# A change to a kernel

A Trainium2 kernel in Tile. Each change is traced through the code before it is run; then its result is given, and at the end why.

## The inputs

From the reference program:

~~~python
D_MODEL = 1024
BATCH = 1
SEQ = 256
DEPTH = 2
HEAD_DIM = 64
N_Q_HEADS = 8
N_KV_HEADS = 2
GROUP = N_Q_HEADS // N_KV_HEADS
WINDOW = 128
ATTN_BLOCK = WINDOW
Q_WIDTH = N_Q_HEADS * HEAD_DIM
KV_WIDTH = N_KV_HEADS * HEAD_DIM
NUM_BUCKETS = 32
MAX_DISTANCE = 128
CONV_CHANNELS = D_MODEL // 2
CONV_WIDTH = 31
EVEN_IN = Q_WIDTH + 2 * KV_WIDTH + 2 * CONV_CHANNELS
EVEN_CAT = Q_WIDTH + CONV_CHANNELS
LRU_WIDTH = D_MODEL
LRU_HEADS = 8
LRU_BLOCK = LRU_WIDTH // LRU_HEADS
LRU_CONV_WIDTH = 4
RG_LRU_C = 8.0
D_FF = 2816
RMS_EPS = 1e-6
LN_EPS = 1e-5
NEG_INF = -1e30
N_EVEN = (DEPTH + 1) // 2
N_ODD = DEPTH // 2
CHUNK = 64
Q_BLOCK = 128
SB_HEADS = 4
MLA_HEADS = 8
MLA_Q_RANK = 256
MLA_KV_RANK = 128
MLA_NOPE = 64
MLA_ROPE = 32
MLA_V = 64
ROPE_THETA = 10000.0
CK_HEADS = 4
CK_LEFT_CHUNKS = 8
REL_CLIP = 128
D_SB = SB_HEADS * HEAD_DIM
D_MLA = MLA_HEADS * MLA_V
D_CK = CK_HEADS * HEAD_DIM
D_MIX = D_SB + D_MLA + D_CK
IN_COLS = sum(IN_SIZES)
N_EXPERTS = 8
TOP_K = 2
def setup_inputs(seed=0):
    out = dict(first_inputs(seed))
    for name, value in second_inputs(seed + 1).items():
        if name != "x":
            out[name + "_2"] = value
    return out
def setup_inputs(seed=0):
    import zlib
    import numpy as np
    out = dict(_drawn_inputs(seed))
    spreads = {}
    factors = {'norm_ffn1': 2.808,
     'norm_mix': 2.686,
     'norm_ffn2': 3.775,
     'attn_sinks': 5.114,
     'conv_ln_g': 3.293,
     'conv_ln_b': 3.085,
     'gate_a_b': 8.0,
     'gate_x_b': 8.0,
     'mla_q_norm_2': 3.516,
     'mla_q_qknorm_2': 3.322,
     'mla_k_qknorm_2': 3.283,
     'ck_q_qknorm_2': 3.94,
     'ck_k_qknorm_2': 6.697}
    for name, (base, spread) in spreads.items():
        noise = np.random.default_rng([zlib.crc32(name.encode()), seed]).standard_normal(out[name].shape)
        drawn = base * np.exp(spread * noise) if base else spread * noise
        out[name] = jnp.asarray(drawn.astype(out[name].dtype))
    for name, factor in factors.items():
        out[name] = (out[name] * factor).astype(out[name].dtype)
    return out
~~~

## The kernel

This version passes the check below. Parts that the changes do not touch are left out, as marked.

~~~python
from contextlib import ExitStack
import numpy as np
import concourse.bass as bass
import concourse.tile as tile
from concourse import mybir
F32 = mybir.dt.float32
F32R = mybir.dt.float32r
I32 = mybir.dt.int32
AF = mybir.ActivationFunctionType
OP = mybir.AluOpType
AX = mybir.AxisListType
D = 1024
# ... lines 13 to 48 left out
ROW = {"f10": 0, "f11": 1, "mx0": 2, "mx1": 3, "f20": 4, "f21": 5, "fin": 6, "go0": 7, "go1": 8, "cq0": 9, "cq1": 10}
COLS = {}
def _cols(parts):
    at = 0
    out = []
    for nm, v in parts:
# ... lines 55 to 57 left out
    return np.concatenate(out, axis=1)
def _tap(w):
    return w.T.reshape(-1, 128, w.shape[0]).transpose(1, 0, 2).reshape(128, -1)
def pack(inp):
    a = {}
    a["x"] = inp["x"][0]
    for nm, f, l in FFNS:
        a[nm] = _pack_ffn(inp[f + "_wg"][l], inp[f + "_wu"][l], inp[f + "_wd"][l])
    w = inp["even_w_in"][0]
    q = w[:, :512].reshape(D, 2, 4, 64).transpose(0, 2, 1, 3).reshape(D, 512)
    w = np.concatenate([w[:, 768:1024], w[:, 1280:1536], w[:, 1024:1280], w[:, 1536:1792], q, w[:, 512:768]], axis=1)
# ... lines 69 to 71 left out
    a["sinks"] = inp["attn_sinks"]
    w = inp["odd_w_in"][0]
    w = np.concatenate([w[:, 1024:], w[:, :1024]], axis=1)
    a["ow_in"] = _pack_in(w, [(c * 512, c * 512 + 512) for c in range(4)])
    g = np.stack([inp["gate_a_w"][0], inp["gate_x_w"][0]])
    a["ogate"] = g.transpose(2, 0, 1, 3).reshape(-1)
    a["ow_out"] = _pack_out(inp["odd_w_out"][0])
    z96 = lambda v: np.concatenate([v, np.zeros(32, v.dtype)])[:, None]
# ... lines 80 to 86 left out
    for l in range(2):
        parts += [
            (f"qk_q{l}", z96(inp["mla_q_qknorm_2"][l])), (f"qk_k{l}", z96(inp["mla_k_qknorm_2"][l])),
            (f"ck_q{l}", np.tile(inp["ck_q_qknorm_2"][l], 2)[:, None]),
            (f"ck_k{l}", np.tile(inp["ck_k_qknorm_2"][l], 2)[:, None]),
        ]
    parts.append(("ada_b", inp["ada_b_2"].reshape(96, 128).T))
    parts.append(("ng", np.stack([inp["norm_mix_2"], inp["norm_ffn_2"]], axis=1).reshape(32, 128).T))
    r = inp["moe_router_2"][0]
    parts.append(("router", r.reshape(8, 128, 8).transpose(1, 0, 2).reshape(128, 64)))
    a["cols"] = _cols(parts)
    pad = lambda *v: np.concatenate([*v, np.zeros(D - sum(len(t) for t in v), np.float32)])[None]
    a["rows"] = np.concatenate(
        [inp["norm_ffn1"], inp["norm_mix"], inp["norm_ffn2"], inp["norm_final"][None], inp["group_out_norm_2"],
         pad(inp["mla_q_norm_2"][0], inp["mla_kv_norm_2"][0]), pad(inp["mla_q_norm_2"][1], inp["mla_kv_norm_2"][1])])
    w = inp["ada_w_2"].reshape(2, 4, 2, 128, 6, D).transpose(0, 4, 1, 3, 2, 5)
    a["ada_w"] = w.reshape(-1)
    cut = np.cumsum([0, 256, 256, 256, 256, 128, 32, 256, 256, 256])
# ... lines 105 to 111 stand in the diff
        a[f"w_q{l}"] = _blk(w, 0, 2, 0, 768)
        w = inp["w_kv_up_2"][l].reshape(128, 8, 2, 64).transpose(0, 2, 1, 3).reshape(128, 1024)
        a[f"w_kv{l}"] = _blk(w, 0, 1, 0, 1024)
        a[f"w_out{l}"] = _pack_out(inp["w_out_2"][l])
    b = inp["ck_rel_bias_2"][:, [0, 2, 1, 3], ::-1]
    a["ck_b"] = b.reshape(8, 257)
    a["dense"] = _pack_ffn(inp["ffn_w_gate_2"][0], inp["ffn_w_up_2"][0], inp["ffn_w_down_2"][0])
    a["moe"] = np.stack([_pack_ffn(inp["moe_w_gate_2"][0, e], inp["moe_w_up_2"][0, e], inp["moe_w_down_2"][0, e])
                         for e in range(8)])
    a["pos"] = inp["positions_2"].reshape(2, 128).T
    p = np.arange(128)
    e = np.arange(8)
    c = np.zeros((128, 1064), np.float32)
    c[:, 0:128] = p[:, None] == p[None]
    c[:, 128:256] = p[:, None] == 127 - p[None]
    c[:, 256:384] = p[:, None] < p[None]
    c[:, 384:512] = -(p[:, None] >= p[None]).astype(np.float32)
    c[:, 512:640] = np.where(p[:, None] < p[None], 0, NEG)
    c[:, 640:768] = p[None] + 1
    c[:, 768:800] = np.tile((10000.0 ** (-np.arange(0, 32, 2) / 32)).astype(np.float32), 2)[None]
# ... lines 132 to 135 left out
    dist = 255 - np.arange(384)
    d = np.clip(dist, 0, 127)
    big = np.minimum(16 + np.floor(np.log(np.maximum(d, 16) / 16) / np.log(8) * 16), 31)
    bucket = np.where(d < 16, d, big)
    ok = (dist >= 0) & (dist < 128)
    o = np.zeros((33, 384), np.float32)
    o[:32] = (np.arange(32)[:, None] == bucket[None]) & ok[None]
    o[32] = np.where(ok, 0, NEG)
# ... lines 144 to 146 left out
class K:
    def __init__(self, ctx, tc, A, out, dbg=None):
        self.tc, self.nc, self.A, self.out, self.dbg = tc, tc.nc, A, out, dbg or {}
        e = ctx.enter_context
        self.cst = e(tc.tile_pool(name="cst", bufs=1))
        self.raw_p = e(tc.tile_pool(name="raw", bufs=4))
# ... lines 153 to 156 left out
        self.ps = e(tc.tile_pool(name="ps", bufs=4, space=bass.MemoryType.PSUM))
# ... lines 158 to 161 left out
    def slot(self, i, shape, dt=F32):
        self.n += 1
        return self.slots.tile(shape, dt, tag=f"s{i}", name=f"s{i}_{self.n}", padded_shape=None)
    def small(self, tag, n, dt=F32, bufs=2):
        return self.sm_p.tile([128, n], dt, tag=tag, name=tag, bufs=bufs)
    def mm(self, n=512, tag="mm"):
        return self.ps.tile([128, n], F32, tag=tag, name=tag, padded_shape=[128, 512])
    def act(self, out, in_, func, **kw):
        return self.nc.scalar.activation(out=out, in_=in_, func=func, **kw)
    def tt(self, out, in0, in1, op):
        return self.nc.vector.tensor_tensor(out=out, in0=in0, in1=in1, op=op)
    def ts(self, out, in0, s1, s2=None, op0=OP.mult, op1=OP.add):
        if s2 is None:
            return self.nc.vector.tensor_scalar(out=out, in0=in0, scalar1=s1, scalar2=None, op0=op0)
        return self.nc.vector.tensor_scalar(out=out, in0=in0, scalar1=s1, scalar2=s2, op0=op0, op1=op1)
    def stt(self, out, in0, s, in1, op0, op1):
        return self.nc.vector.scalar_tensor_tensor(out=out, in0=in0, scalar=s, in1=in1, op0=op0, op1=op1)
    def setup(self):
# ... lines 180 to 183 left out
        self.ident = self.cst.tile([128, 128], F32, name="ident")
# ... lines 185 to 190 left out
        self.mhalf = self.cst.tile([128, 16], F32, name="mhalf")
# ... lines 192 to 200 left out
        self.upper = c[:, 128:256]
        self.negtri = c[:, 256:384]
        self.negmask = c[:, 384:512]
        self.iota = c[:, 512:640]
        self.inv = c[:, 640:672]
        self.um = c[0:1, 672:800]
        self.vm = c[0:1, 800:864]
        self.before = c[:, 864:928].rearrange("p (e j) -> p e j", e=8)
# ... lines 209 to 219 left out
        self.sinks = (sk[:, 0:8], sk[:, 8:16])
    def col(self, name, i=None, j=None):
        at, n = COLS[name]
        i, j = (0, n) if i is None else (i, i + 1 if j is None else j)
        return self.cols_t[:, at + i:at + j]
    def piece(self, src, off, nk, n, split=True):
        nc = self.nc
        raw = self.raw_p.tile([128, 2048], F32, tag="raw", name="raw")
# ... lines 228 to 231 left out
        per = max(1, 1024 // n)
# ... lines 233 to 247 left out
        mm = self.nc.tensor.matmul
# ... lines 249 to 254 left out
    def mm3_groups(self, out, xs, groups, c0, n, first, last):
        k = 0
        for gi, g in enumerate(groups):
            self.mm3(out, xs[k:k + len(g)], [(h[:, c0:c0 + n], l[:, c0:c0 + n]) for h, l in g],
                     first and gi == 0, last and gi == len(groups) - 1)
            k += len(g)
    def rstd(self, ss, n, eps, tag="r"):
        y = self.small(tag + "y", n)
        v = self.small(tag + "v", n)
        if n <= 16:
            self.nc.gpsimd.tensor_scalar(out=v, in0=ss, scalar1=eps, scalar2=None, op0=OP.add)
            self.nc.gpsimd.tensor_tensor(out=y, in0=v, in1=self.mhalf[:, :n], op=OP.pow)
        else:
            self.rstd_into(v, y, self.small(tag + "t", n), ss, 1.0, eps)
        return y
# ... lines 270 to 272 left out
        for _ in range(3):
# ... lines 274 to 292 left out
    def bcast_row(self, out, src, off, n, engine=None):
        (engine or self.nc.gpsimd).dma_start(out=out, in_=bass.AP(tensor=src.tensor, offset=src.offset + off, ap=[[0, 128], [1, n]]))
    def gain_row(self, name, i, n=D, engine=None):
        t = self.slot(i, [128, n])
        self.bcast_row(t, self.A["rows"], ROW[name] * D, n, engine)
        return t
    def split_T(self, xT, t, src, groups=(0, 1)):
        h, l = xT
        for g in groups:
# ... lines 302 to 305 left out
            pv = p.rearrange("p (k n) -> p k n", k=4)
# ... lines 307 to 319 left out
    def ffn(self, src, base, xk, tiles, finish, side=None, packed=None, tick=None, ext=()):
        nc = self.nc
        off = [base]
# ... lines 323 to 338 left out
        acc = {(t, h): self.mm(512, "acc") for t in tiles for h in range(2)}
# ... lines 340 to 360 left out
        def up_chunk(c):
# ... lines 362 to 371 left out
            banks = {}
            for j in range(2):
                ps = [nxt(4, n), nxt(4, n)] if n == 512 else [nxt(8, n)]
# ... lines 375 to 386 left out
        def trans_chunk(c):
            c0, n = CHUNKS[c]
            par = c % 2
            for i, t in enumerate(tiles):
                p = self.mm()
                if t == packed:
# ... lines 393 to 396 left out
                    sv = p[:, :m * 64].rearrange("p (k n) -> p k n", k=m)
# ... lines 398 to 442 left out
    def fmajor(self, out, xT, groups, c0, n=128):
        mm = self.nc.tensor.matmul
        todo = []
        k0 = 0
        for g in groups:
            for i, (h, l) in enumerate(g):
                todo.append((h[:, c0:c0 + n], xT[0][:, k0 + i, :]))
                todo.append((h[:, c0:c0 + n], xT[1][:, k0 + i, :]))
            for i, (h, l) in enumerate(g):
                todo.append((l[:, c0:c0 + n], xT[0][:, k0 + i, :]))
            k0 += len(g)
        for j, (a, b) in enumerate(todo):
            mm(out=out, lhsT=a, rhs=b, start=j == 0, stop=j == len(todo) - 1)
    def tmajor(self, out, xT, t, groups, c0, n):
        xs = [tuple(v[:, k, t * 128:(t + 1) * 128] for v in xT) for k in range(8)]
        self.mm3_groups(out, xs, groups, c0, n, True, True)
    def in_block(self, src, off, n):
        nk = 4 if n > 256 else 8
        out = []
        for k0 in range(0, 8, nk):
            out += self.piece(src, off, nk, n)
            off += 128 * nk * n
        return out, off
    def out_proj(self, src, xT, finish, halves=False):
        acc = {(t, h): self.mm(512, "acc") for t in range(2) for h in range(2)}
        off = 0
        ws = {}
        for kg in range(2):
            for h in range(2):
                ws[kg, h] = self.piece(src, off, 4, 512)
                off += 128 * 2048
        def go(t, kg, h):
            self.mm3_groups(acc[t, h], [tuple(v[:, kg * 4 + k, t * 128:(t + 1) * 128] for v in xT) for k in range(4)],
                            ws[kg, h], 0, 512, kg == 0, kg == 1)
        if halves:
            for t in range(2):
                for h in range(2):
                    go(t, 0, h)
        for t in range(2):
            for kg in range(1 if halves else 0, 2):
                for h in range(2):
                    go(t, kg, h)
            finish(t, [acc[t, 0], acc[t, 1]])
# ... lines 486 to 492 stand in the diff
            nh = len(heads)
            nm = self.small("nm", nh, bufs=4)
# ... lines 495 to 513 stand in the diff
        nb = len(order) * nk
        for b0 in range(0, nb, 4):
            pt = self.mm()
            n = min(4, nb - b0)
            for b in range(n):
                nc.tensor.transpose(pt[:, b * 128:(b + 1) * 128], p_sb[:, (b0 + b) * 128:(b0 + b + 1) * 128], self.ident)
            if (b0 // 4) % 2 == 0:
                self.act(pt_sb[:, b0 * 128:(b0 + n) * 128], pt[:, :n * 128], AF.Copy)
            else:
                nc.vector.tensor_copy(out=pt_sb[:, b0 * 128:(b0 + n) * 128], in_=pt[:, :n * 128])
        for i, hd in enumerate(order):
            for kb in range(nk):
                nc.tensor.matmul(out=o[:, hd * 64:(hd + 1) * 64],
                                 lhsT=pt_sb[:, (i * nk + kb) * 128:(i * nk + kb + 1) * 128],
                                 rhs=values(kb, hd), start=kb == 0, stop=kb == nk - 1)
    def even_mixer(self, xT, finish):
        nc, A = self.nc, self.A
        src = A["ew_in"]
        oh = self.slot(5, [33, 384 + 8 + 384])
        nc.gpsimd.dma_start(out=oh[:, 0:384], in_=A["oneh"])
        nc.gpsimd.dma_start(out=oh[0:32, 384:392], in_=A["relb"])
# ... lines 535 to 540 left out
        bias = self.slot(5, [128, 8, 256])
        nc.gpsimd.dma_start(out=bias, in_=bass.AP(tensor=rd.tensor, offset=rd.offset, ap=[[1, 128], [384, 8], [1, 256]]))
        sinks = self.sinks
# ... lines 544 to 547 left out
        qT = qkv[:, 0:1024].rearrange("p (m n) -> p m n", m=4)
        kT = qkv[:, 1024:1280]
        v = qkv[:, 1280:1536].rearrange("p (t n) -> p t n", t=2)
        off = 0
        for b in range(2):
            wa, off = self.in_block(src, off, 512)
# ... lines 554 to 560 left out
        wq, off = self.in_block(src, off, 512)
        pq = [self.mm() for _ in range(2)]
# ... lines 563 to 566 left out
        wkv, off = self.in_block(src, off, 256)
        pk = self.mm(256)
        self.fmajor(pk, xT, wkv, 0)
        self.act(kT, pk, AF.Copy)
        pv = self.mm(256)
# ... lines 572 to 581 left out
        pr = self.slot(6, [128, 2048])
        pt = self.slot(7, [128, 2048])
        osb = self.slot(0, [128, 2, 512])
        for t in range(2):
            nk = t + 1
            hb = 4 // nk
            banks = []
            for h0 in range(0, 8, hb):
                j = h0 // 4
                b = self.mm(512, "acc")
                view = b[:, :hb * nk * 128].rearrange("p (h k) -> p h k", h=hb)
                nc.tensor.matmul(out=view, lhsT=self.flip, rhs=bias[:, h0:h0 + hb, 256 - nk * 128:256],
                                 start=True, stop=False)
                for i in range(hb):
                    hd = h0 + i
# ... lines 597 to 599 left out
            rinv = self.small("rinv", 8)
# ... lines 601 to 625 left out
        sv = self.mm(256)
# ... lines 627 to 636 left out
    def decay(self):
# ... lines 638 to 641 left out
        s2 = self.small("l2", 8, bufs=1)
        c8 = self.small("c8", 16, bufs=1)
        self.pin(self.act(u, lam, AF.Abs))
        self.act(u, u, AF.Exp, scale=-1.0)
        self.pin(self.ts(s, u, 2.0, op0=OP.add))
# ... lines 647 to 658 left out
    def odd_mixer(self, xT, finish):
        nc, A = self.nc, self.A
        src = A["ow_in"]
# ... lines 662 to 669 left out
        off = 0
        for blk in range(2):
            w, off = self.in_block(src, off, 512)
# ... lines 673 to 685 left out
        for g, bn, dst in ((0, "ga_b", r), (1, "gx_b", ig)):
# ... lines 687 to 697 left out
        for blk in range(2):
            w, off = self.in_block(src, off, 512)
# ... lines 700 to 719 left out
    def ada(self):
        nc, A = self.nc, self.A
        cs = self.cst.tile([128, 8], F32, name="cs")
        self.act(cs, self.col("c"), AF.Silu)
        self.mod_d = self.dr.tile([96, 128], F32, name="mod")
        for l in range(2):
            mc = self.small("modc", 48, bufs=1)
            for s in range(6):
                acc = self.slot(11, [128, D])
                for pc in range(4):
                    raw = self.piece(A["ada_w"], ((l * 6 + s) * 4 + pc) * 128 * 2048, 1, 2048, split=False)
                    for i in range(2):
                        k = 2 * pc + i
                        src = raw[:, i * D:(i + 1) * D]
# ... lines 734 to 755 left out
    def mod_row(self, l, s, i):
        t = self.slot(i, [128, D])
        self.bcast_row(t, self.mod_d, (l * 6 + s) * D, D)
        return t
    def norm_mod(self, t, shift, gain, xT, src=None, r=None, both=None):
        r = self.stat_rstd() if r is None else r
        src = self.x[t] if src is None else src
# ... lines 763 to 782 left out
    def final_norm_mod(self, t, shift, gain, xT):
        nc, ss = self.nc, self.ss
# ... lines 785 to 794 left out
    def rope_tables(self):
        nc = self.nc
        pi = self.small("posi", 2, I32, bufs=1)
        nc.gpsimd.dma_start(out=pi, in_=self.A["pos"])
        pf = self.small("posf", 2, bufs=1)
        self.pin(nc.vector.tensor_copy(out=pf, in_=pi))
        two_pi = 2 * np.pi
        c1 = 6.28125
        c2 = float(np.float32(np.floor((two_pi - c1) * 2.0 ** 20) / 2.0 ** 20))
        c3 = float(np.float32(two_pi - c1 - c2))
# ... lines 805 to 809 left out
        for t in range(2):
            self.ts(av[:, t], self.inv, pf[:, t:t + 1])
        magic = 1.5 * 2.0 ** 23
        for which, quarter in ((0, 0.0), (1, 0.25)):
            self.ts(k, ang, 1.0 / two_pi, quarter)
            self.ts(k, k, magic, magic, OP.add, OP.subtract)
            r = self.sc[:, which].rearrange("p t n -> p (t n)")
            self.stt(r, k, -c1, ang, OP.mult, OP.add)
            self.stt(r, k, -c2, r, OP.mult, OP.add)
            self.stt(r, k, -c3, r, OP.mult, OP.add)
            if which:
                self.ts(r, r, float(np.float32(np.pi / 2)), op0=OP.add)
            self.ts(r, r, 3.1415925, -3.1415925, OP.min, OP.max)
            self.act(r, r, AF.Sin)
        self.ts(self.sc[:, 0, :, 0:16], self.sc[:, 0, :, 0:16], -1.0)
    def rope(self, out, src, t, nh, tmp):
        cos = self.sc[:, 1, t][:, None, :].to_broadcast([128, nh, 32])
        s0 = self.sc[:, 0, t, 0:16][:, None, :].to_broadcast([128, nh, 16])
        s1 = self.sc[:, 0, t, 16:32][:, None, :].to_broadcast([128, nh, 16])
        self.tt(tmp[:, :, 0:16], src[:, :, 16:32], s0, OP.mult)
        self.tt(tmp[:, :, 16:32], src[:, :, 0:16], s1, OP.mult)
        self.tt(out, src, cos, OP.mult)
        self.tt(out, out, tmp, OP.add)
    def mixer(self, l, xT, finish):
# ... lines 834 to 839 stand in the diff
        rd = self.dr.tile([4, 384], F32, name=f"ckd{l}")
        nc.gpsimd.dma_start(out=rd, in_=rt[0:4, :])
        cb = self.slot(8, [128, 4, 256])
        nc.gpsimd.dma_start(out=cb, in_=bass.AP(tensor=rd.tensor, offset=rd.offset, ap=[[1, 128], [384, 4], [1, 256]]))
        nc.vector.memset(cb[64:128, :, 192:256], NEG)
        nrow = self.slot(6, [128, 384])
        self.bcast_row(nrow, A["rows"], ROW[f"cq{l}"] * D, 384)
        pre = self.slot(2, [128, 2, 960])
# ... lines 848 to 947 stand in the diff
                view = b[:, :2 * nk * 128].rearrange("p (h k) -> p h k", h=2)
                mm(out=view, lhsT=self.flip, rhs=cb[:, 2 * j:2 * j + 2, 256 - nk * 128:256], start=True, stop=False)
                for i in range(2):
                    mm(out=view[:, i], lhsT=tT[64 * j:64 * j + 64, i, t * 128:(t + 1) * 128],
                       rhs=tT[64 * j:64 * j + 64, 2 + i, 0:nk * 128], start=False, stop=i == 1)
                banks.append((view, [2 * j, 2 * j + 1]))
            rinv = self.small("rinv4", 4)
            ob = self.mm(256)
            self.softmax_av(nk, banks, ppt[:, 0], ppt[:, 1],
                            lambda kb, pl: vv[:, kb, 768 + (2 * (pl % 2) + pl // 2) * 64:768 + (2 * (pl % 2) + pl // 2) * 64 + 64],
                            ob, rinv)
# ... lines 959 to 1042 stand in the diff
        rr = self.small("rtr", 128, F32R, bufs=1).rearrange("p (k e) -> p k e", k=8)
        self.pin(self.act(rr[:, :, 0:8], rt, AF.Copy))
        self.tt(rr[:, :, 8:16], rt, rr[:, :, 0:8].bitcast(F32), OP.subtract)
        self.rr = rr
        self.lg = self.small("lg", 16, bufs=1).rearrange("p (t e) -> p t e", t=2)
    def logits(self, t, xT):
        mm = self.nc.tensor.matmul
        p = self.mm(128)
        for k in range(8):
            for a in range(2):
                mm(out=p[0:16, :], lhsT=self.rr[:, k], rhs=xT[a][:, k, t * 128:(t + 1) * 128],
                   start=k == 0 and a == 0, stop=k == 7 and a == 1)
        s = self.small("lgT", 128, bufs=1)
        self.act(s[0:16, :], p[0:16, :], AF.Copy)
        q = self.mm(8)
        mm(out=q, lhsT=s[0:16, :], rhs=self.fold[0:16, :], start=True, stop=True)
        self.nc.vector.tensor_copy(out=self.lg[:, t], in_=q)
    def moe(self, h, res):
        nc, A = self.nc, self.A
        mm = nc.tensor.matmul
        self.in_moe = True
        lg = self.lg
        def sm(tag, n=16):
            return self.small(tag, n, bufs=1).rearrange("p (t e) -> p t e", t=2)
        b4 = lambda v: v[:, :, None, :].to_broadcast([128, 2, 8, 8])
        e4 = lambda v: v[:, :, :, None].to_broadcast([128, 2, 8, 8])
# ... lines 1069 to 1073 left out
        self.tt(c2, c2, self.before[:, None].to_broadcast([128, 2, 8, 8]), OP.mult)
        sel = sm("sel")
        nc.vector.tensor_reduce(out=sel, in_=tmp8[:, 0:256].rearrange("p (t e j) -> p t e j", t=2, e=8), axis=AX.X, op=OP.add)
        self.ts(sel, sel, 1.5, op0=OP.is_lt)
        pp = self.mm(24)
        sel_f = sel.rearrange("p t e -> p (t e)")
        mm(out=pp[:, 0:16], lhsT=self.upper, rhs=sel_f, start=True, stop=False)
        mm(out=pp[:, 8:16], lhsT=self.ones, rhs=sel[:, 0], start=False, stop=True)
        pos = sm("pos")
        self.stt(pos, pp[:, 0:16].rearrange("p (t e) -> p t e", t=2), 1.0, sel, OP.add, OP.mult)
        mm(out=pp[:, 16:24], lhsT=self.ones, rhs=sel[:, 0], start=True, stop=False)
        mm(out=pp[:, 16:24], lhsT=self.ones, rhs=sel[:, 1], start=False, stop=True)
# ... lines 1086 to 1097 left out
        def gather(s, nb, tab, got):
            m, one, oneT = tab
            eT = self.slot(s % 2, [128, 2, 8, 128], F32R)
            pk = m[:, 1024:2048].rearrange("p (k n) -> p k n", k=8) if nb == 2 else None
            for b in range(nb):
                w = 64 if b else 128
                for g in range(2):
                    for a in range(2):
# ... lines 1106 to 1111 left out
                        pv = p[:, 0:4 * w].rearrange("p (k n) -> p k n", k=4)
                        dst = pk[:, g * 4:g * 4 + 4, a * 64:a * 64 + 64] if b else eT[:, a, g * 4:g * 4 + 4, :]
# ... lines 1114 to 1142 left out
        for _ in range(5):
# ... lines 1144 to 1190 left out
        self.ts(place, place, 128.0, op0=OP.add)
        self.tt(pov, pos, place[:, None, :].to_broadcast([128, 2, 8]), OP.subtract)
        y = self.slot(9, [128, 2, D])
        def expert(src, nb, first, got, tick=None, g2=None):
# ... lines 1195 to 1252 left out
        def store():
            for t in range(2):
                for hh in range(2):
                    sl = slice(hh * 512, (hh + 1) * 512)
# ... lines 1257 to 1259 left out
        with self.tc.If(flag > 128):
            now = self.small("now", 8, bufs=1)
            nc.vector.memset(now, 0.0)
            pc = self.small("pc", 4, bufs=1)
            tmp = sm("ovt")
            hot = self.small("hot", 8, bufs=1)
            with self.tc.For_i(0, 8, 1) as e:
                self.tt(hot, self.iota8, now, OP.is_equal)
                for a, v in ((0, pov), (1, gate)):
                    self.tt(tmp, v, hot[:, None, :].to_broadcast([128, 2, 8]), OP.mult)
                    nc.vector.tensor_reduce(out=pc[:, 2 * a:2 * a + 2], in_=tmp, axis=AX.X, op=OP.add)
                self.ts(now, now, 1.0, op0=OP.add)
                src = A["moe"][bass.ds(e, 1)].rearrange("a n -> (a n)")
                got = rest(make(0, 1, [pc[:, t:t + 1] for t in range(2)], lambda: [pc[:, 2 + t:3 + t] for t in range(2)]))
                expert(src, 1, False, got, None, g2)
            store()
def emit(tc, A, out, dbg=None):
    with ExitStack() as ctx:
        k = K(ctx, tc, A, out, dbg)
        ada = k.ada()
        late = {("f10", 1): k.setup_cols, ("f10", 2): k.rope_tables, ("f10", 3): k.decay, ("f21", 4): k.route_w}
        seq = [("f10", "a0_ffn1"), ("mx0", "a0_mix"), ("f20", "a0_ffn2"), ("f11", "a1_ffn1"), ("mx1", "a1_mix"),
               ("f21", "a1_ffn2"), ("b0", "b0_mix"), ("d0", "b0_ffn"), ("b1", "b1_mix"), ("e1", "b1_ffn")]
        def prep(name):
            st = {"h": [None, None]}
            mod = {"b0": (0, 0), "d0": (0, 3), "b1": (1, 0), "e1": (1, 3)}.get(name)
            def rows():
# ... lines 1287 to 1293 stand in the diff
                st["xT"] = k.new_xT()
                if name == "e1":
                    st["both"] = k.slot(11, [128, 2, D])
            def stat(t, h):
                if "g" not in st:
                    rows()
                k.stat(t, h, st.get("fin"))
            def norm(t):
                if name == "b0":
                    k.final_norm_mod(t, st["sh"], st["g"], st["xT"])
                elif mod:
                    st["h"][t] = k.norm_mod(t, st["sh"], st["g"], st["xT"], both=st.get("both"))
                else:
                    k.norm_row(t, st["g"], st["xT"])
                if name == "e1":
                    k.logits(t, st["xT"])
                    if t == 0:
                        st["h"][0] = k.keep_parts(0, st["h"][0])
            return st, stat, norm
        st, stat, norm = prep("f10")
# ... lines 1314 to 1317 left out
        for i, (nm, dn) in enumerate(seq):
            xT, h = st["xT"], st["h"]
            if nm == "e1":
                k.moe(h, lambda: k.mod_row(1, 5, 8))
                break
            st, stat, norm = prep(seq[i + 1][0])
            rows = {}
            xk = lambda t, k, xT=xT: tuple(v[:, k, t * 128:(t + 1) * 128] for v in xT)
            def fin(t, acc, nm=nm, stat=stat, norm=norm, dn=dn, rows=rows):
                if nm[0] in "bd" and not rows:
                    rows["g"] = k.mod_row(int(nm[1]), 2 if nm[0] == "b" else 5, 9)
                for h in range(2):
                    if nm[0] in "bd":
# ... lines 1331 to 1372 left out
~~~

## The check

Each version is built for the chip and then run in the instruction-level simulator with its race detector on. The run must end, and the outputs must be finite and agree with the reference within bounds. A version can fail by a data race, a semaphore race, a deadlock, NaN or inf, wrong values, a read of memory that it has not written, or a refusal by the build. The simulator fills memory that was never written with NaN and refuses most reads of bytes that still belong to an earlier tile. Tile gives a tile its slot at its first write; tiles of one tag take their slots in the order in which the code first writes them, while other ready work may be reordered; a deadlock over slots is found when the kernel is built. The race detector takes semaphore waits and drains, with what follows from them, as order. Queue order serves between TensorE's matmuls and transposes, except in the row-tile case below; on another engine it does not order a compute instruction's write after an earlier compute instruction's read, whatever the distance. It also counts as data races, when nothing orders them, two engines on one PSUM bank and 32-partition quadrant, reads included; two matmuls from different row tiles of one tiling mode into one bank and quadrant; and two Pool instructions in which different Q7 cores both read or both write the same 16 partitions, the cores being counted from each operand's start partition. A wait on an engine's compute instruction covers its earlier compute instructions. Most reads of SBUF or PSUM bytes last written under another tensor's name are refused, padding included.

## Change 1, to the kernel above

~~~diff
--- before.py
+++ after.py
@@ -105,7 +105,7 @@
     s = [slice(cut[i], cut[i + 1]) for i in range(9)]
     for l in range(2):
         w = inp["w_in_2"][l]
-        w = np.concatenate([w[:, s[i]] for i in (3, 4, 5, 6, 7, 0, 1, 2, 8)], axis=1)
+        w = np.concatenate([w[:, s[i]] for i in (3, 4, 5, 0, 1, 6, 7, 2, 8)], axis=1)
         a[f"w_in{l}"] = _pack_in(w, [(0, 416), (416, 928), (928, 1440), (1440, 1952)])
         w = inp["w_q_up_2"][l].reshape(256, 8, 96)
         w = np.concatenate([w[:, :, :64].reshape(256, 512), w[:, :, 64:].reshape(256, 256)], axis=1)
@@ -486,7 +486,7 @@
     def full_res(self, t, acc, h):
         xs = self.x[t][:, h * 512:(h + 1) * 512]
         self.tt(xs, acc[h], xs, OP.add)
-    def softmax_av(self, nk, banks, p_sb, pt_sb, values, o, rinv, sinks=None, scale=1.0):
+    def softmax_av(self, nk, banks, p_sb, pt_sb, values, o, rinv, sinks=None, scale=None):
         nc = self.nc
         at = 0
         for view, heads in banks:
@@ -495,19 +495,18 @@
             nc.vector.tensor_reduce(out=nm, in_=view, axis=AX.X, op=OP.max, negate=True)
             if sinks is not None:
                 self.tt(nm, nm, sinks[1][:, heads[0]:heads[0] + nh], OP.min)
-            if scale != 1.0:
-                self.ts(nm, nm, scale)
+            if scale is not None:
+                self.tt(nm, nm, scale[:, heads[0]:heads[0] + nh], OP.mult)
             sums = self.small("sums", nh, bufs=4)
             ps = p_sb[:, at:at + nh * nk * 128].rearrange("p (h k) -> p h k", h=nh)
             for i in range(nh):
-                self.act(ps[:, i], view[:, i], AF.Exp, bias=nm[:, i:i + 1], scale=scale, accum_out=sums[:, i:i + 1])
+                self.act(ps[:, i], view[:, i], AF.Exp, bias=nm[:, i:i + 1],
+                         scale=1.0 if scale is None else scale[:, heads[i]:heads[i] + 1], accum_out=sums[:, i:i + 1])
             if sinks is not None:
                 es = self.small("es", nh, bufs=4)
                 self.tt(es, sinks[0][:, heads[0]:heads[0] + nh], nm, OP.add)
                 self.act(es, es, AF.Exp)
                 self.tt(sums, sums, es, OP.add)
-            for i, hd in enumerate(heads):
-                pass
             nc.vector.reciprocal(out=rinv[:, at // (nk * 128):at // (nk * 128) + nh], in_=sums)
             at += nh * nk * 128
         order = [hd for _, heads in banks for hd in heads]
@@ -834,6 +833,7 @@
         nc, A = self.nc, self.A
         src = A[f"w_in{l}"]
         mm = nc.tensor.matmul
+        tr = nc.tensor.transpose
         rt = self.slot(11, [128, 384])
         nc.gpsimd.dma_start(out=rt[0:4, 127:384], in_=A["ck_b"][4 * l:4 * l + 4, :])
         nc.vector.tensor_copy(out=rt[0:4, 0:127], in_=rt[0:4, 127:128].to_broadcast([4, 127]))
@@ -848,100 +848,162 @@
         vv = self.slot(9, [128, 2, 1024])
         tT = self.slot(10, [128, 8, 256])
         cqT = self.slot(3, [128, 2, 3, 256], F32R)
+        jk = self.slot(11, [128, 2048])
         kr = pre[:, :, 896:960].rearrange("p t (h n) -> p t h n", h=2)
+        krs = self.small("krs", 2)
         off = 0
         w, off = self.in_block(src, off, 416)
         for t in range(2):
             p = self.mm(416)
             self.tmajor(p, xT, t, w, 0, 416)
-            jk = self.slot(11, [128, 1536])
             ss = self.small("cqs", 2)
             self.act(jk[:, 0:256], p[:, 0:256], AF.Square, scale=1.0 / 16, accum_out=ss[:, 0:1])
             self.act(jk[:, 256:384], p[:, 256:384], AF.Square, scale=128.0 ** -0.5, accum_out=ss[:, 1:2])
             r = self.rstd(ss, 2, 1e-6, tag="cq")
             self.stt(pre[:, t, 0:256], p[:, 0:256], r[:, 0:1], nrow[:, 0:256], OP.mult, OP.mult)
             self.stt(pre[:, t, 256:384], p[:, 256:384], r[:, 1:2], nrow[:, 256:384], OP.mult, OP.mult)
-            self.rope(kr[:, t, 0:1], p[:, 384:416].rearrange("p (h n) -> p h n", h=1), t, 1, kr[:, t, 1:2])
             q = self.mm(384)
             for k in range(3):
-                nc.tensor.transpose(q[:, k * 128:(k + 1) * 128], pre[:, t, k * 128:(k + 1) * 128], self.ident)
+                tr(q[:, k * 128:(k + 1) * 128], pre[:, t, k * 128:(k + 1) * 128], self.ident)
             qv = q.rearrange("p (k n) -> p k n", k=3)
             hv = cqT[:, 0, :, t * 128:(t + 1) * 128]
             self.act(hv, qv, AF.Copy)
             self.tt(cqT[:, 1, :, t * 128:(t + 1) * 128], qv, hv.bitcast(F32), OP.subtract)
-        w, off = self.in_block(src, off, 512)
-        for t in range(2):
-            p = self.mm()
-            self.tmajor(p, xT, t, w, 0, 512)
-            jk = self.slot(11, [128, 1536])
-            self.act(jk[:, 0:512], p, AF.Square, scale=0.125)
-            ss = self.small("ckss", 8)
-            nc.vector.tensor_reduce(out=ss, in_=jk[:, 0:512].rearrange("p (h n) -> p h n", h=8), axis=AX.X, op=OP.add)
-            r = self.rstd(ss, 8, 1e-6, tag="ck")
-            self.tt(pre[:, t, 384:896].rearrange("p (h n) -> p h n", h=8), p.rearrange("p (h n) -> p h n", h=8),
-                    r[:, :, None].to_broadcast([128, 8, 64]), OP.mult)
-            q = self.mm()
-            for k in range(4):
-                nc.tensor.transpose(q[:, k * 128:(k + 1) * 128], pre[:, t, 384 + k * 128:512 + k * 128], self.ident)
-            qv = q.rearrange("p (k n) -> p k n", k=4)
-            self.act(tT[:, 0:2, t * 128:(t + 1) * 128], qv[:, 0:2], AF.Copy, scale=self.col(f"ck_q{l}"))
-            self.ts(tT[:, 2:4, t * 128:(t + 1) * 128], qv[:, 2:4], self.col(f"ck_k{l}"))
+            self.act(jk[:, 384:416], p[:, 384:416], AF.Square, scale=96.0 ** -0.5, accum_out=krs[:, t:t + 1])
+            self.rope(kr[:, t, 0:1], p[:, 384:416].rearrange("p (h n) -> p h n", h=1), t, 1, kr[:, t, 1:2])
         wq = self.piece(A[f"w_q{l}"], 0, 2, 768)
         wkv = self.piece(A[f"w_kv{l}"], 0, 1, 1024)
-        qT = self.slot(6, [128, 8, 256])
-        kT = self.slot(7, [128, 8, 256])
-        for t in range(2):
-            cx = [(cqT[:, 0, k, t * 128:(t + 1) * 128], cqT[:, 1, k, t * 128:(t + 1) * 128]) for k in range(3)]
-            qk = self.slot(4 + t, [128, 2, 8, 96])
-            pn = self.mm(512, "acc")
-            self.mm3_groups(pn, cx[0:2], wq, 0, 512, True, True)
-            pr = self.mm(256, "acc")
-            self.mm3_groups(pr, cx[0:2], wq, 512, 256, True, True)
-            pk = self.mm(512, "acc")
-            self.mm3_groups(pk, cx[2:3], wkv, 0, 512, True, True)
-            pv = self.mm(512, "acc")
-            self.mm3_groups(pv, cx[2:3], wkv, 512, 512, True, True)
-            self.act(qk[:, 0, :, 0:64], pn.rearrange("p (h n) -> p h n", h=8), AF.Copy)
-            self.act(qk[:, 1, :, 0:64], pk.rearrange("p (h n) -> p h n", h=8), AF.Copy)
-            jk = self.slot(11, [128, 1536])
-            self.rope(qk[:, 0, :, 64:96], pr.rearrange("p (h n) -> p h n", h=8), t, 8,
-                      jk[:, 0:256].rearrange("p (h n) -> p h n", h=8))
-            nc.vector.tensor_copy(out=qk[:, 1, :, 64:96], in_=kr[:, t, 0:1].to_broadcast([128, 8, 32]))
-            self.act(vv[:, t, 0:512], pv, AF.Copy)
-            qf = qk.rearrange("p a h n -> p (a h) n")
-            jk = self.slot(11, [128, 1536])
-            self.act(jk, qk.rearrange("p a h n -> p (a h n)"), AF.Square, scale=96.0 ** -0.5)
-            ss = self.small("qkss", 16)
-            nc.vector.tensor_reduce(out=ss, in_=jk.rearrange("p (h n) -> p h n", h=16), axis=AX.X, op=OP.add)
-            r = self.rstd(ss, 16, 1e-6, tag="qk")
-            self.tt(qf, qf, r[:, :, None].to_broadcast([128, 16, 96]), OP.mult)
-            for a, dst, nm in ((0, qT, "qk_q"), (1, kT, "qk_k")):
-                for g in range(2):
-                    q = self.mm()
-                    for i in range(4):
-                        nc.tensor.transpose(q[0:96, i * 128:(i + 1) * 128], qk[:, a, g * 4 + i, :], self.ident)
-                    o = dst[0:96, g * 4:g * 4 + 4, t * 128:(t + 1) * 128]
-                    qv = q[0:96, :].rearrange("p (h n) -> p h n", h=4)
-                    if a == 0:
-                        self.act(o, qv, AF.Copy, scale=self.col(f"{nm}{l}")[0:96])
-                    else:
-                        self.ts(o, qv, self.col(f"{nm}{l}")[0:96])
         w, off = self.in_block(src, off, 512)
         for b in range(2):
             p = self.mm()
             for m in range(2):
                 self.fmajor(p[:, m * 256:(m + 1) * 256], xT, w, (2 * b + m) * 128)
             self.act(tT[:, 4 + 2 * b:6 + 2 * b, :], p.rearrange("p (m n) -> p m n", m=2), AF.Copy, scale=0.125 if b == 0 else 1.0)
+        qT = self.slot(6, [128, 8, 256])
+        kT = self.slot(7, [128, 8, 256])
+        rq = []
+        for t in range(2):
+            cx = [(cqT[:, 0, k, t * 128:(t + 1) * 128], cqT[:, 1, k, t * 128:(t + 1) * 128]) for k in range(3)]
+            qk = self.slot(4 + t, [128, 2, 8, 96])
+            pk = self.mm(512, "acc")
+            self.mm3_groups(pk, cx[2:3], wkv, 0, 512, True, True)
+            pn = self.mm(512, "acc")
+            self.mm3_groups(pn, cx[0:2], wq, 0, 512, True, True)
+            pr = self.mm(256, "acc")
+            self.mm3_groups(pr, cx[0:2], wq, 512, 256, True, True)
+            pv = self.mm(512, "acc")
+            self.mm3_groups(pv, cx[2:3], wkv, 512, 512, True, True)
+            heads = lambda v: v.rearrange("p (h n) -> p h n", h=8)
+            ss = self.small("qkss", 8)
+            sq = jk[:, 512 * t:512 * t + 512]
+            self.act(sq, pk, AF.Square, scale=96.0 ** -0.5)
+            nc.vector.tensor_reduce(out=ss, in_=heads(sq), axis=AX.X, op=OP.add)
+            rk = self.small("rk", 16)
+            nc.gpsimd.tensor_scalar(out=rk[:, 8:16], in0=ss, scalar1=krs[:, t:t + 1], scalar2=1e-6, op0=OP.add, op1=OP.add)
+            nc.gpsimd.tensor_tensor(out=rk[:, 0:8], in0=rk[:, 8:16], in1=self.mhalf[:, 0:8], op=OP.pow)
+            self.tt(qk[:, 1, :, 0:64], heads(pk), rk[:, 0:8, None].to_broadcast([128, 8, 64]), OP.mult)
+            self.tt(qk[:, 1, :, 64:96], kr[:, t, 0:1].to_broadcast([128, 8, 32]), rk[:, 0:8, None].to_broadcast([128, 8, 32]), OP.mult)
+            self.act(qk[:, 0, :, 0:64], heads(pn), AF.Copy)
+            self.rope(qk[:, 0, :, 64:96], heads(pr), t, 8, heads(jk[:, 1792:2048]))
+            self.act(vv[:, t, 0:512], pv, AF.Copy)
+            for a, dst, nm in ((0, qT, "qk_q"), (1, kT, "qk_k")):
+                for g in range(2):
+                    q = self.mm()
+                    for i in range(4):
+                        tr(q[0:96, i * 128:(i + 1) * 128], qk[:, a, g * 4 + i, :], self.ident)
+                    o = dst[0:96, g * 4:g * 4 + 4, t * 128:(t + 1) * 128]
+                    qv = q[0:96, :].rearrange("p (h n) -> p h n", h=4)
+                    if g == 0:
+                        self.act(o, qv, AF.Copy, scale=self.col(f"{nm}{l}")[0:96])
+                    else:
+                        self.ts(o, qv, self.col(f"{nm}{l}")[0:96])
+            sv = jk[:, 1024:1792]
+            self.act(sv, qk[:, 0].rearrange("p h n -> p (h n)"), AF.Square, scale=96.0 ** -0.5)
+            s2 = self.small("qss", 8)
+            nc.vector.tensor_reduce(out=s2, in_=heads(sv), axis=AX.X, op=OP.add)
+            rq.append(self.rstd(s2, 8, 1e-6, tag=f"rq{t}"))
+        za = [self.mm(512, "acc") for _ in range(2)]
+        zbb = self.mm(512, "acc")
+        zb = [zbb[:, 0:256], zbb[:, 256:512]]
+        for j in range(2):
+            h = slice(64 * j, 64 * j + 64)
+            for i in range(2):
+                mm(out=za[j][:, i * 256:(i + 1) * 256], lhsT=tT[h, 6 + i, 0:128], rhs=tT[h, 4 + i, 0:256],
+                   start=i == 0, stop=i == 1, skip_group_check=True)
+                mm(out=zb[j][:, i * 128:(i + 1) * 128], lhsT=tT[h, 6 + i, 128:256], rhs=tT[h, 4 + i, 128:256],
+                   start=i == 0 and j == 0, stop=i == 1 and j == 1, skip_group_check=True)
+        sp = self.raw_p.tile([128, 2, 1024], F32, tag="raw", name="sp")
+        nones = self.small("nones", 128, bufs=1)
+        nc.vector.memset(nones, -1.0)
+        for j in range(2):
+            s = sp[:, j, 0:768]
+            self.act(s[:, 0:512], za[j], AF.Abs)
+            self.act(s[:, 512:768], zb[j], AF.Abs)
+            self.act(s, s, AF.Exp, scale=-1.0)
+            self.act(s, s, AF.Ln, bias=1.0)
+            self.stt(s[:, 0:512], za[j], 0.0, s[:, 0:512], OP.max, OP.add)
+            self.stt(s[:, 512:768], zb[j], 0.0, s[:, 512:768], OP.max, OP.add)
+            up = self.upper[:, None, :].to_broadcast([128, 2, 128])
+            sa = s[:, 0:512].rearrange("p (i n) -> p i n", i=2)
+            sb = s[:, 512:768].rearrange("p (i n) -> p i n", i=2)
+            self.tt(sa[:, :, 0:128], sa[:, :, 0:128], up, OP.mult)
+            self.tt(sb, sb, up, OP.mult)
+        w, off = self.in_block(src, off, 512)
+        for t in range(2):
+            p = self.mm()
+            self.tmajor(p, xT, t, w, 0, 512)
+            pq = pre[:, t, 384:896]
+            self.act(pq, p, AF.Square, scale=0.125)
+            ss = self.small("ckss", 8)
+            nc.vector.tensor_reduce(out=ss, in_=pq.rearrange("p (h n) -> p h n", h=8), axis=AX.X, op=OP.add)
+            r = self.rstd(ss, 8, 1e-6, tag="ck")
+            self.tt(pq.rearrange("p (h n) -> p h n", h=8), p.rearrange("p (h n) -> p h n", h=8),
+                    r[:, :, None].to_broadcast([128, 8, 64]), OP.mult)
+            q = self.mm()
+            for k in range(4):
+                tr(q[:, k * 128:(k + 1) * 128], pre[:, t, 384 + k * 128:512 + k * 128], self.ident)
+            qv = q.rearrange("p (k n) -> p k n", k=4)
+            self.act(tT[:, 0:2, t * 128:(t + 1) * 128], qv[:, 0:2], AF.Copy, scale=self.col(f"ck_q{l}"))
+            self.ts(tT[:, 2:4, t * 128:(t + 1) * 128], qv[:, 2:4], self.col(f"ck_k{l}"))
         w, off = self.in_block(src, off, 512)
         for t in range(2):
             p = self.mm()
             self.tmajor(p, xT, t, w, 0, 512)
             self.act(vv[:, t, 512:1024], p, AF.Copy)
         o = self.slot(0, [128, 2, D])
-        grow = self.gain_row(f"go{l}", 1)
+        gb = self.slot(1, [128, 2, D])
+        grow = gb[:, 0]
+        self.bcast_row(grow, A["rows"], ROW[f"go{l}"] * D, D)
+        nmk = self.negmask[:, None, :].to_broadcast([128, 2, 128])
+        for j in range(2):
+            a = za[j].rearrange("p (i n) -> p i n", i=2)
+            b = zb[j].rearrange("p (i n) -> p i n", i=2)
+            sa = sp[:, j, 0:512].rearrange("p (i n) -> p i n", i=2)
+            sb = sp[:, j, 512:768].rearrange("p (i n) -> p i n", i=2)
+            kw = dict(start=False, stop=False, skip_group_check=True)
+            mm(out=b, lhsT=self.negtri, rhs=sb, **kw)
+            mm(out=b, lhsT=self.ident, rhs=nmk, start=False, stop=True, skip_group_check=True)
+            mm(out=a, lhsT=self.negtri, rhs=sa, **kw)
+            mm(out=a[:, :, 128:256], lhsT=nones, rhs=sb, **kw)
+            mm(out=a[:, :, 0:128], lhsT=self.ident, rhs=nmk, start=False, stop=True, skip_group_check=True)
+        for j in range(2):
+            self.act(sp[:, j, 512:768], zb[j], AF.Exp)
+            self.act(sp[:, j, 0:512], za[j], AF.Exp)
+        swa = sp[:, :, 0:512].rearrange("p j (i n) -> p j i n", i=2)
+        swb = sp[:, :, 512:768].rearrange("p j (i n) -> p j i n", i=2)
+        ob = self.mm()
         for t in range(2):
+            for h in range(4):
+                i, j = h // 2, h % 2
+                dst = ob[:, t * 256 + h * 64:t * 256 + h * 64 + 64]
+                vh = lambda kb: vv[:, kb, 512 + h * 64:512 + h * 64 + 64]
+                mm(out=dst, lhsT=swa[:, j, i, t * 128:(t + 1) * 128], rhs=vh(0), start=True, stop=t == 0)
+                if t:
+                    mm(out=dst, lhsT=swb[:, j, i], rhs=vh(1), start=False, stop=True)
+        self.act(o[:, :, 0:256], ob.rearrange("p (t n) -> p t n", t=2), AF.Copy)
+        def band(t):
             nk = t + 1
-            ppt = self.slot(11, [128, 2, 1024])
+            ppt = self.slot(11, [128, 2, 1024]) if t else gb[:, 1].rearrange("p (a n) -> p a n", a=2)
             banks = []
             for j in range(2):
                 b = self.mm(512, "acc")
@@ -959,84 +1021,48 @@
             self.tt(o[:, t, 768:1024].rearrange("p (i j d) -> p j i d", i=2, j=2),
                     ob.rearrange("p (j i d) -> p j i d", i=2, j=2),
                     rinv.rearrange("p (j i) -> p j i", j=2)[:, :, :, None].to_broadcast([128, 2, 2, 64]), OP.mult)
-        za = [self.mm(512, "acc") for _ in range(2)]
-        zb = [self.mm(256, "acc") for _ in range(2)]
-        for j in range(2):
-            h = slice(64 * j, 64 * j + 64)
-            for i in range(2):
-                mm(out=za[j][:, i * 256:(i + 1) * 256], lhsT=tT[h, 6 + i, 0:128], rhs=tT[h, 4 + i, 0:256],
-                   start=i == 0, stop=i == 1, skip_group_check=True)
-                mm(out=zb[j][:, i * 128:(i + 1) * 128], lhsT=tT[h, 6 + i, 128:256], rhs=tT[h, 4 + i, 128:256],
-                   start=i == 0, stop=i == 1, skip_group_check=True)
-        sp = self.slot(4, [128, 1536])
-        sw = self.slot(5, [128, 1536])
-        zs = [(za[0], 0, 512), (za[1], 512, 512), (zb[0], 1024, 256), (zb[1], 1280, 256)]
-        for z, at, n in zs:
-            self.act(sp[:, at:at + n], z, AF.Abs)
-        self.act(sp, sp, AF.Exp, scale=-1.0)
-        self.act(sp, sp, AF.Ln, bias=1.0)
-        for z, at, n in zs:
-            self.stt(sp[:, at:at + n], z, 0.0, sp[:, at:at + n], OP.max, OP.add)
-        spa = sp[:, 0:1024].rearrange("p (j i n) -> p j i n", j=2, i=2)
-        spb = sp[:, 1024:1536].rearrange("p (j i n) -> p j i n", j=2, i=2)
-        up = self.upper[:, None, None, :].to_broadcast([128, 2, 2, 128])
-        self.tt(spa[:, :, :, 0:128], spa[:, :, :, 0:128], up, OP.mult)
-        self.tt(spb, spb, up, OP.mult)
-        nones = self.small("nones", 128, bufs=1)
-        nc.vector.memset(nones, -1.0)
-        nmk = self.negmask[:, None, :].to_broadcast([128, 2, 128])
-        for j in range(2):
-            a = za[j].rearrange("p (i n) -> p i n", i=2)
-            b = zb[j].rearrange("p (i n) -> p i n", i=2)
-            kw = dict(start=False, stop=False, skip_group_check=True)
-            mm(out=a, lhsT=self.negtri, rhs=spa[:, j], **kw)
-            mm(out=a[:, :, 128:256], lhsT=nones, rhs=spb[:, j], **kw)
-            mm(out=a[:, :, 0:128], lhsT=self.ident, rhs=nmk, start=False, stop=True, skip_group_check=True)
-            mm(out=b, lhsT=self.negtri, rhs=spb[:, j], **kw)
-            mm(out=b, lhsT=self.ident, rhs=nmk, start=False, stop=True, skip_group_check=True)
-        for z, at, n in zs:
-            self.act(sw[:, at:at + n], z, AF.Exp)
-        swa = sw[:, 0:1024].rearrange("p (j i n) -> p j i n", j=2, i=2)
-        swb = sw[:, 1024:1536].rearrange("p (j i n) -> p j i n", j=2, i=2)
-        ob = self.mm()
-        for t in range(2):
-            for h in range(4):
-                i, j = h // 2, h % 2
-                dst = ob[:, t * 256 + h * 64:t * 256 + h * 64 + 64]
-                vh = lambda kb: vv[:, kb, 512 + h * 64:512 + h * 64 + 64]
-                mm(out=dst, lhsT=swa[:, j, i, t * 128:(t + 1) * 128], rhs=vh(0), start=True, stop=t == 0)
-                if t:
-                    mm(out=dst, lhsT=swb[:, j, i], rhs=vh(1), start=False, stop=True)
-        self.act(o[:, :, 0:256], ob.rearrange("p (t n) -> p t n", t=2), AF.Copy)
-        mT = (self.slot(2, [128, 8, 256], F32R), self.slot(3, [128, 8, 256], F32R))
-        for t in range(2):
+        def lowrank(t):
             nk = t + 1
             hb = 4 // nk
-            pp = self.slot(4, [128, 2048])
-            pt = self.slot(5, [128, 2048])
+            if t:
+                pp, pt = self.slot(5, [128, 2048]), self.slot(2, [128, 2048])
+            else:
+                pb = self.slot(4, [128, 2, 1024])
+                pp, pt = pb[:, 0], pb[:, 1]
             banks = []
             for h0 in range(0, 8, hb):
                 b = self.mm(512, "acc")
                 view = b[:, :hb * nk * 128].rearrange("p (h k) -> p h k", h=hb)
                 for i in range(hb):
                     mm(out=view[:, i], lhsT=qT[0:96, h0 + i, t * 128:(t + 1) * 128], rhs=kT[0:96, h0 + i, 0:nk * 128],
-                       start=True, stop=False)
-                    mm(out=view[:, i, nk * 128 - 64:nk * 128], lhsT=self.um, rhs=self.vm, start=False, stop=True)
+                       start=i == 0, stop=False, skip_group_check=True)
+                mm(out=view[:, :, nk * 128 - 64:nk * 128], lhsT=self.um, rhs=self.vm[:, None, :].to_broadcast([1, hb, 64]),
+                   start=False, stop=True, skip_group_check=True)
                 banks.append((view, list(range(h0, h0 + hb))))
             rinv = self.small("rinv", 8)
             ob = self.mm()
-            self.softmax_av(nk, banks, pp, pt, lambda kb, hd: vv[:, kb, hd * 64:hd * 64 + 64], ob, rinv)
+            self.softmax_av(nk, banks, pp, pt, lambda kb, hd: vv[:, kb, hd * 64:hd * 64 + 64], ob, rinv, scale=rq[t])
             self.tt(o[:, t, 256:768].rearrange("p (h d) -> p h d", h=8), ob.rearrange("p (h d) -> p h d", h=8),
                     rinv[:, :, None].to_broadcast([128, 8, 64]), OP.mult)
+        mT = (self.slot(3, [128, 8, 256], F32R), self.slot(10, [128, 8, 256], F32R))
+        def group_norm(t):
             ss = self.small("gss", 3)
-            jk = self.slot(11, [128, 1536])
-            cuts = ((0, 256), (256, 768), (768, 1024))
-            for g, (a, b) in enumerate(cuts):
-                self.act(jk[:, a:b], o[:, t, a:b], AF.Square, scale=(b - a) ** -0.5, accum_out=ss[:, g:g + 1])
+            jg = self.mm(512)
+            cuts = ((0, 256), (768, 1024), (256, 768))
+            for a, b in cuts:
+                g = (a + 255) // 256 - (a == 768)
+                self.act(jg[:, 0:b - a], o[:, t, a:b], AF.Square, scale=(b - a) ** -0.5, accum_out=ss[:, g:g + 1])
             r = self.rstd(ss, 3, 1e-6, tag="go")
-            for g, (a, b) in enumerate(cuts):
+            for a, b in cuts:
+                g = (a + 255) // 256 - (a == 768)
                 self.stt(o[:, t, a:b], o[:, t, a:b], r[:, g:g + 1], grow[:, a:b], OP.mult, OP.mult)
             self.split_T(mT, t, o[:, t])
+        band(0)
+        lowrank(0)
+        band(1)
+        group_norm(0)
+        lowrank(1)
+        group_norm(1)
         self.out_proj(A[f"w_out{l}"], mT, finish)
     def route_w(self):
         rt = self.col("router").rearrange("p (k e) -> p k e", k=8)
@@ -1287,7 +1313,7 @@
                 if name == "b0":
                     st["fin"] = k.gain_row("fin", 8)
                 if mod:
-                    st["sh"] = k.mod_row(mod[0], mod[1], 10)
+                    st["sh"] = k.mod_row(mod[0], mod[1], 2 if name in ("d0", "e1") else 10)
                     st["g"] = k.mod_row(mod[0], mod[1] + 1, 4 if name == "b0" else 8)
                 else:
                     st["g"] = k.first_gain if name == "f10" else k.gain_row(name, 8)
~~~

### Trace

1. Hunks in order.
- pack: `w_in` columns become (3,4,5,0,1,6,7,2,8), so the stick-breaking q/k block precedes the chunked q/k block.
- `softmax_av`: `scale` becomes a per-head [128, 8] tile, used on `nm` and as the Exp scale.
- `tr` alias.
- mixer front: one `jk` [128, 2048] in slot 11, new `krs`, key norm through `rk` on GpSimd, query norm deferred into `rq`. `za` and `zbb` move up; `zb[0]` and `zb[1]` become halves of one "acc" tile. `sp` moves to tag "raw". `gb` is slot 1. `band(t)` is defined.
- mixer back: `lowrank(t)` with slots 4, 5, 2 and one mask matmul per bank; `mT` in slots 3 and 10; `group_norm(t)` with PSUM scratch `jg` and a new index `g`.
- emit: the shift row for "d0" and "e1" goes to slot 2.

2. Do the packed columns match the reads? Widths are s3 256, s4 128, s5 32, giving block (0,416). Block two (416,928) is s0,s1, read by the `fmajor` loop into `tT[:, 4:8]`, which now comes second. Block three is s6,s7, read by the `ckss` loop. Block four is s2,s8 into `vv[:, t, 512:1024]`. The order agrees.

3. Is the key norm the same sum? `sq` holds pk²/96 per head over 64 columns, `krs[:, t]` holds the square sum over `p[:, 384:416]` divided by 96, taken before the rotation, which keeps the norm. `rk[:, 8:16]` = ss + krs + 1e-6, `rk[:, 0:8]` its power −0.5. Both GpSimd instructions take SBUF operands starting at partition 0, so each Q7 core reads its own 16 partitions. `krs[:, 0]` and `krs[:, 1]` are written in the first loop, before these reads. `jk` ranges: `sq` 0:512 and 512:1024, `sv` 1024:1792, rope scratch 1792:2048, all within 2048.

4. Is the deferred query scale exact? `rq[t]` is positive per token and head, and query tokens are the partitions of `view`. Exp computes r·s + r·(−max), with `nm` multiplied by `scale[:, heads[0]:heads[0] + nh]`; heads in `lowrank` are contiguous ranges. The mask is scaled by r also; `NEG` is left out, so its margin cannot be computed here.

5. The z matmuls, by hand. `zb = [zbb[:, 0:256], zbb[:, 256:512]]`, and `self.mm(512, "acc")` pads to [128, 512] fp32, one 2 KiB bank. TensorE issues:
- j=0, i=0: `za[0][:, 0:256]`, then `zbb[:, 0:128]`, start true, operands `tT[0:64]`.
- j=0, i=1: `za[0][:, 256:512]`, then `zbb[:, 128:256]`, operands `tT[0:64]`.
- j=1, i=0: `za[1][:, 0:256]`, then `zbb[:, 256:384]`, operands `tT[64:128]`.
- j=1, i=1: `za[1][:, 256:512]`, then `zbb[:, 384:512]`, operands `tT[64:128]`.

The written-bits are right: only the first matmul into `zbb` has start, the other three find clear bits on disjoint columns and overwrite.

6. Are the j=0 and j=1 writes into `zbb` ordered? K is 64, so j=0 runs in the row tile at partition 0 and j=1 in the row tile at partition 64, the same 64-row tiling mode. Each output has M=128 (`lhsT=tT[h, 6 + i, 128:256]`), so both cover all four quadrants of the bank. Before the change `zb = [self.mm(256, "acc") for _ in range(2)]` gave each row tile its own bank. The Trainium skill, "PSUM — Partial Sum Buffer", states that different row tiles must not access one bank at the same time, that software has to synchronise them, and that disjoint columns of one bank still collide.

7. Does any wait fall between `zbb[:, 128:256]` (j=0, i=1) and `zbb[:, 256:384]` (j=1, i=0)? The only instruction between them is the write of `za[1][:, 0:256]`. It may wait for its slot, but the fourth "acc" set (`pk`, `pn`, `pr`, `pv` of t=1) releases on readers that precede the j=0 writes. Its operands `tT[:, 4:8]` were written by the two `act` copies long before. No ScalarE or VectorE read of `zbb` sits between: `self.act(s[:, 512:768], zb[j], AF.Abs)` comes after all eight matmuls in program order. If the scheduler delayed the `za[1]` write, nothing makes it wait on a reader of `zb[0]` either. The two matmuls have queue order alone, which the check does not accept across row tiles. This is a PSUM race on every schedule.

8. Can the build stop earlier over "raw" slots? The tag has four. `sp` holds one from its first Abs until the `swa`/`swb` matmuls. `wq`, `wkv` and block two have their last readers before `sp` is needed downstream. Blocks three and four take two pieces each (nk=4); with three free slots the fourth piece waits for the slot of an earlier piece, which does not depend on `sp`. The body of `piece` is left out, so how long a raw slot is held is not visible. No cycle shows.

9. "acc" slots: `za[0]`, `za[1]`, `zbb` take three of four until the Exp reads; blocks three and four use tag "mm". `band` needs two banks, `lowrank(0)` two, `lowrank(1)` four (hb=2), each freed by its own Exp. No hold-and-wait.

10. Numbered slots. Slot 11: `rt`, `jk` (last read in the t=1 query norm), then `ppt` in `band(1)`. Slot 4: `qk` t=0, then `pb`. Slot 10: `tT` is last read by `band(1)`'s matmuls; `mT[1]` is first written in `group_norm(0)` after it. Slot 3: `cqT` is done. Slot 2: `pre`, then `pt` in `lowrank(1)`, then the shift row, written from `fin` after `out_proj` starts; it left slot 10 because `mT[1]` lives through `out_proj`. Sizes stay within 2048 floats: `gb[:, 1]` gives 512 each for `band(0)`, which needs 4·128; `pb` halves 1024 for 8·128.

11. The index `g = (a + 255) // 256 - (a == 768)`: a=0 gives 255//256 = 0; a=768 gives 1023//256 − 1 = 2; a=256 gives 511//256 = 1. All three columns of `ss` are written once, and `jg[:, 0:b - a]` is an fp32 ScalarE write of at most 512 columns.

12. `lowrank` bits: start on i=0 clears the bank, later heads overwrite their own columns, and the mask matmul adds onto set bits in the last 64 columns of each head. The K=96 and K=1 operands both start at partition 0. Whether the one-partition zero-step moving operand `self.vm` passes the builder is not settled by the printed lines; `nmk` has the same form with more partitions.

13. Weighing. The shared bank `zbb`, written from row tiles 0 and 64 with queue order only (steps 5 to 7), is a certain race, met in the first mixer of this kind. A slot deadlock or a build refusal would come earlier, but steps 8 to 12 show neither. The forecast is a data race on the PSUM bank of `zbb`.

Verdict before the run: it fails with a data race (chance of passing: 7 in 100).

### Result

The version failed with a data race.

~~~text
PsumBankConflict: PSUM bank conflict (core 0): PE WRITE(acc_8231) and the earlier PE WRITE(acc_8231) both use PSUM bank 6, partitions 0-31, and nothing orders them: the earlier instruction is PE instruction #5022 and engine PE is only synchronized with PE instructions through #5018. PSUM collision: two Tensor Engine matmuls from different row tiles (stationary operands at SBUF partitions 0 and 64, tiling mode 64x128) write the same PSUM bank quadrant (partitions 0-127 and 0-127) without ordering. The PE array runs different row tiles of one tiling mode concurrently; on trn2 this is NRT error 1004 (PSUM_COLLISION) at 4 or more fp32 columns per matmul and silently wrong sums at 1-2 columns.
Prior Instruction I-8235 :  PE Matmult out=[dt.float32@acc_8231_set+128:[[512, 128], [1, 128]]] in=[dt.float32@s10_151_7841_set+1408:[[2048, 64], [1, 128]], dt.float32@s10_151_7841_set+1920:[[2048, 64], [1, 128]]] start_tensor_calc=False stop_tensor_calc=False tile_size=(64, 128) tile_position=(0, 0) 
Current Instruction I-8237 :  PE Matmult out=[dt.float32@acc_8231_set+256:[[512, 128], [1, 128]]] in=[dt.float32@s10_151_7841_set+132224:[[2048, 64], [1, 128]], dt.float32@s10_151_7841_set+132736:[[2048, 64], [1, 128]]] start_tensor_calc=False stop_tensor_calc=False tile_size=(64, 128) tile_position=(64, 0) 
~~~

## Trying a fix

Steps 5 to 7 found this fault: I-8235 writes `acc_8231` from +128 at tile position (64-row mode) (0, 0), and I-8237 from +256 at (64, 0). These are the second and third `zbb` writes. Here each row tile gets its own bank and its own start.

~~~diff
--- before.py
+++ after.py
@@ -924,6 +924,5 @@
             rq.append(self.rstd(s2, 8, 1e-6, tag=f"rq{t}"))
         za = [self.mm(512, "acc") for _ in range(2)]
-        zbb = self.mm(512, "acc")
-        zb = [zbb[:, 0:256], zbb[:, 256:512]]
+        zb = [self.mm(256, "acc") for _ in range(2)]
         for j in range(2):
             h = slice(64 * j, 64 * j + 64)
@@ -932,5 +931,5 @@
                    start=i == 0, stop=i == 1, skip_group_check=True)
                 mm(out=zb[j][:, i * 128:(i + 1) * 128], lhsT=tT[h, 6 + i, 128:256], rhs=tT[h, 4 + i, 128:256],
-                   start=i == 0 and j == 0, stop=i == 1 and j == 1, skip_group_check=True)
+                   start=i == 0, stop=i == 1, skip_group_check=True)
         sp = self.raw_p.tile([128, 2, 1024], F32, tag="raw", name="sp")
         nones = self.small("nones", 128, bufs=1)
~~~

Each z bank then takes 64-row matmuls from one row tile only, and each start clears its own bank. The four z tiles fill the "acc" slots, but blocks three and four use tag "mm", and `band(0)` asks for "acc" only after the Exp reads, so no slot cycle appears. A later fault may have been hidden: the scaled mask margin, the shift row in slot 2, or the broadcast mask operand. Passing is likelier than not. Chance of passing: 77 in 100.

The patched version passed the check.

The pass confirms that the padded `zb[0]` and `zb[1]` cure the bank conflict, each with its own start, and that the three risks named in the forecast did not show in this check; the patched version was not run on a chip. The patch gives up the shared bank and the spare "acc" slot, so `band(0)` cannot take its first bank before a z tile is released. The early z block stays.

## Why change 1 failed

The deciding rule is in the message and in the Trainium skill, "PSUM — Partial Sum Buffer": two row tiles of one tiling mode must not write one bank and quadrant unsynchronised. The original kernel had the same matmuls, protected by a bank per `zb[j]`.

By that page, these 128-column writes, if they overlap in time on a chip, would raise error 1004. The failing version was not run on a chip.

The trace in hindsight. Steps 5 to 7 decided it: the shared bank, the row tiles, and the reported pair.

Step 7 has one slip: it calls `pk`, `pn`, `pr`, `pv` of t=1 the fourth "acc" set, while they are the mixer's second set of four tiles; its conclusion does not depend on the count.

Step 4 rested on the left-out `NEG`, step 8 on the left-out body of `piece`, and step 12 left the broadcast `self.vm` operand open. The failing version was built and reached the simulator, so neither a slot deadlock nor a refusal of that operand occurred. Step 9 counted three "acc" slots for the z tiles; the patched version takes all four and still passed. It keeps the deferred `rq` scale and the single mask matmul, which settles step 4 in the simulator for these inputs only. The trace named no second fault, and none showed.

To carry over. When a change merges two PSUM tiles into column halves of one bank, check the start partition of the operands of every matmul that writes it. Matmuls from different row tiles of one tiling mode that write one bank and 32-partition quadrant need separate banks, or a wait or an explicit drain that orders the later one after the earlier, even on disjoint columns with correct start flags.
